# A change to a kernel

A Trainium2 kernel in Tile. Each change is traced through the code before it is run; then its result is given, and at the end why.

## The reference

~~~python
import jax, jax.numpy as jnp
from jax import lax
import numpy as np
D_MODEL = 2048
BATCH = 1
SEQ = 256
DEPTH = 2
CTX_LEN = 256
GRID_W = 64
D_MIX = D_MODEL
HEAD_DIM = 128
ATTN_W = D_MIX // 2
N_HEADS = ATTN_W // HEAD_DIM
N_KV_HEADS = 2
GQA_GROUP = N_HEADS // N_KV_HEADS
KV_W = N_KV_HEADS * HEAD_DIM
POOL_W = D_MIX // 4
POOL_WINDOWS = (2, 4, 8, 16)
POOL_GROUPS = len(POOL_WINDOWS)
POOL_GC = POOL_W // POOL_GROUPS
FOURIER_W = D_MIX - ATTN_W - POOL_W
FOURIER_GROUPS = 4
FOURIER_GC = FOURIER_W // FOURIER_GROUPS
OFF_Q = 0
OFF_K = OFF_Q + ATTN_W
OFF_V = OFF_K + KV_W
OFF_POOL = OFF_V + KV_W
OFF_FOURIER = OFF_POOL + POOL_W
OFF_GATE = OFF_FOURIER + FOURIER_W
IN_W = OFF_GATE + D_MIX
Q_BLOCK = 128
ROPE_THETA = 10000.0
AXIS_ROT = HEAD_DIM // 2
EPS = 1e-6
kernel_name = "hybrid_gqa_pool_fourier_prefix_dit"
def rmsnorm(x, g):
    xf = x.astype(jnp.float32)
    y = xf * lax.rsqrt(jnp.mean(xf * xf, axis=-1, keepdims=True) + EPS)
    return (y * g.astype(jnp.float32)).astype(x.dtype)
def axial_rope_tables(n):
    rows_count = n // GRID_W
    row = jnp.broadcast_to(jnp.arange(rows_count, dtype=jnp.float32)[:, None], (rows_count, GRID_W)).reshape(-1)
    col = jnp.broadcast_to(jnp.arange(GRID_W, dtype=jnp.float32)[None, :], (rows_count, GRID_W)).reshape(-1)
    inv = ROPE_THETA ** (-jnp.arange(0, AXIS_ROT, 2, dtype=jnp.float32) / AXIS_ROT)
    ang = jnp.stack([row[:, None] * inv, col[:, None] * inv], axis=1)
    return jnp.cos(ang), jnp.sin(ang)
def apply_axial_rope(x, cos, sin):
    B, N, H, _ = x.shape
    xr = x.astype(jnp.float32).reshape(B, N, H, 2, 2, AXIS_ROT // 2)
    x1, x2 = xr[..., 0, :], xr[..., 1, :]
    c = cos[None, :, None]
    s = sin[None, :, None]
    out = jnp.stack([x1 * c - x2 * s, x2 * c + x1 * s], axis=-2)
    return out.reshape(B, N, H, HEAD_DIM).astype(x.dtype)
def attend(qg, keys, vals):
    s = jnp.einsum('bqkgd,bskd->bkgqs', qg, keys, preferred_element_type=jnp.float32) * (HEAD_DIM ** -0.5)
    p = jax.nn.softmax(s, axis=-1).astype(vals.dtype)
    return jnp.einsum('bkgqs,bskd->bqkgd', p, vals)
def latent_attention(q, k, v, kc, vc):
    B, N = q.shape[:2]
    keys = jnp.concatenate([kc, k], axis=1)
    vals = jnp.concatenate([vc, v], axis=1)
    nb = N // Q_BLOCK
    qb = q.reshape(B, nb, Q_BLOCK, N_KV_HEADS, GQA_GROUP, HEAD_DIM).transpose(1, 0, 2, 3, 4, 5)
    o = lax.map(lambda qi: attend(qi, keys, vals), qb)
    return o.transpose(1, 0, 2, 3, 4, 5).reshape(B, N, ATTN_W)
def context_attention(qc, kc, vc):
    B, C = qc.shape[:2]
    qg = qc.reshape(B, C, N_KV_HEADS, GQA_GROUP, HEAD_DIM)
    return attend(qg, kc, vc).reshape(B, C, ATTN_W)
def multiscale_pool(u, pool_w, pool_scale):
    B, N, _ = u.shape
    uf = u.astype(jnp.float32).reshape(B, N, POOL_GROUPS, POOL_GC)
    cs = jnp.concatenate([jnp.zeros((B, 1, POOL_GROUPS, POOL_GC), jnp.float32), jnp.cumsum(uf, axis=1)], axis=1)
    t = jnp.arange(N, dtype=jnp.int32)
    outs = []
    for gi, win in enumerate(POOL_WINDOWS):
        lo = jnp.clip(t - win // 2, 0, N - 1)
        hi = jnp.clip(t + (win - win // 2) - 1, 0, N - 1)
        cnt = (hi - lo + 1).astype(jnp.float32)
        csg = cs[:, :, gi]
        win_sum = jnp.take(csg, hi + 1, axis=1) - jnp.take(csg, lo, axis=1)
        outs.append(win_sum / cnt[None, :, None] - uf[:, :, gi])
    pooled = jnp.stack(outs, axis=2).astype(u.dtype)
    y = jnp.einsum('bngc,gcd->bngd', pooled, pool_w).reshape(B, N, POOL_W)
    return y * pool_scale
def fourier_mix(u, fourier_w):
    B, N, _ = u.shape
    uf = u.astype(jnp.float32).reshape(B, N, FOURIER_GROUPS, FOURIER_GC)
    f = jnp.fft.fft2(uf, axes=(1, 3), norm='ortho').real.astype(u.dtype)
    return jnp.einsum('bngc,gcd->bngd', f, fourier_w).reshape(B, N, FOURIER_W)
def split_proj(p):
    return (p[..., OFF_Q:OFF_K], p[..., OFF_K:OFF_V], p[..., OFF_V:OFF_POOL],
            p[..., OFF_POOL:OFF_FOURIER], p[..., OFF_FOURIER:OFF_GATE], p[..., OFF_GATE:])
def merge_branches(att, u_pool, u_four, g, pool_w, pool_scale, fourier_w, w_out):
    mixed = jnp.concatenate([att, multiscale_pool(u_pool, pool_w, pool_scale), fourier_mix(u_four, fourier_w)], axis=-1)
    return (mixed * jax.nn.silu(g)) @ w_out
def setup_inputs(seed: int = 0) -> dict:
    key = jax.random.key(seed)
    ks = jax.random.split(key, 20)
    f32 = jnp.float32
    nrm = lambda k, shape: jax.random.normal(k, shape, f32)
    return {
        "x": nrm(ks[0], (BATCH, SEQ, D_MODEL)),
        "c": nrm(ks[1], (BATCH, D_MODEL)),
        "ctx": nrm(ks[2], (BATCH, CTX_LEN, D_MODEL)),
        "c_ctx": nrm(ks[3], (D_MODEL,)),
        "ada_w": nrm(ks[4], (DEPTH, D_MODEL, 3 * D_MODEL)) * (0.5 * D_MODEL ** -0.5),
        "ada_b": nrm(ks[5], (DEPTH, 3 * D_MODEL)) * 0.01,
        "norm_g": 1.0 + 0.02 * nrm(ks[6], (DEPTH, D_MODEL)),
        "w_in": nrm(ks[7], (DEPTH, D_MODEL, IN_W)) * (D_MODEL ** -0.5),
        "q_norm_g": 1.0 + 0.02 * nrm(ks[8], (DEPTH, HEAD_DIM)),
        "k_norm_g": 1.0 + 0.02 * nrm(ks[9], (DEPTH, HEAD_DIM)),
        "pool_w": nrm(ks[10], (DEPTH, POOL_GROUPS, POOL_GC, POOL_GC)) * (POOL_GC ** -0.5),
        "pool_scale": 1.0 + 0.02 * nrm(ks[11], (DEPTH, POOL_W)),
        "fourier_w": nrm(ks[12], (DEPTH, FOURIER_GROUPS, FOURIER_GC, FOURIER_GC)) * (FOURIER_GC ** -0.5),
        "w_out": nrm(ks[13], (DEPTH, D_MIX, D_MODEL)) * (D_MIX ** -0.5),
        "final_norm_g": 1.0 + 0.02 * nrm(ks[14], (D_MODEL,)),
    }
def reference(x, c, ctx, c_ctx, ada_w, ada_b, norm_g, w_in, q_norm_g, k_norm_g,
              pool_w, pool_scale, fourier_w, w_out, final_norm_g):
    B, N, _ = x.shape
    C = ctx.shape[1]
    cos, sin = axial_rope_tables(N)
    xc = ctx
    for l in range(DEPTH):
        last = l == DEPTH - 1
        shift, scale, gate = jnp.split(jax.nn.silu(c) @ ada_w[l] + ada_b[l], 3, axis=-1)
        shift_c, scale_c, gate_c = jnp.split(jax.nn.silu(c_ctx) @ ada_w[l] + ada_b[l], 3, axis=-1)
        h = rmsnorm(x, norm_g[l]) * (1.0 + scale[:, None]) + shift[:, None]
        hc = rmsnorm(xc, norm_g[l]) * (1.0 + scale_c) + shift_c
        if last:
            pkv = hc @ w_in[l][:, OFF_K:OFF_POOL]
            kc, vc = pkv[..., :KV_W], pkv[..., KV_W:]
        else:
            qc, kc, vc, upc, ufc, gc = split_proj(hc @ w_in[l])
        kc = rmsnorm(kc.reshape(B, C, N_KV_HEADS, HEAD_DIM), k_norm_g[l])
        vc = vc.reshape(B, C, N_KV_HEADS, HEAD_DIM)
        q, k, v, up, uf, g = split_proj(h @ w_in[l])
        q = apply_axial_rope(rmsnorm(q.reshape(B, N, N_HEADS, HEAD_DIM), q_norm_g[l]), cos, sin)
        k = apply_axial_rope(rmsnorm(k.reshape(B, N, N_KV_HEADS, HEAD_DIM), k_norm_g[l]), cos, sin)
        v = v.reshape(B, N, N_KV_HEADS, HEAD_DIM)
        att = latent_attention(q, k, v, kc, vc)
        out = merge_branches(att, up, uf, g, pool_w[l], pool_scale[l], fourier_w[l], w_out[l])
        x_new = x + gate[:, None] * out
        if not last:
            qc = rmsnorm(qc.reshape(B, C, N_HEADS, HEAD_DIM), q_norm_g[l])
            attc = context_attention(qc, kc, vc)
            outc = merge_branches(attc, upc, ufc, gc, pool_w[l], pool_scale[l], fourier_w[l], w_out[l])
            xc = xc + gate_c * outc
        x = x_new
    return rmsnorm(x, final_norm_g)
_drawn_inputs = setup_inputs
def setup_inputs(seed=0):
    import zlib
    import numpy as np
    out = dict(_drawn_inputs(seed))
    spreads = {}
    factors = {'ctx': 5.366,
     'ada_b': 8.0,
     'norm_g': 8.0,
     'q_norm_g': 8.0,
     'k_norm_g': 8.0,
     'pool_scale': 8.0,
     'final_norm_g': 2.787}
    for name, (base, spread) in spreads.items():
        noise = np.random.default_rng([zlib.crc32(name.encode()), seed]).standard_normal(out[name].shape)
        drawn = base * np.exp(spread * noise) if base else spread * noise
        out[name] = __import__('jax').numpy.asarray(drawn.astype(out[name].dtype))
    for name, factor in factors.items():
        out[name] = (out[name] * factor).astype(out[name].dtype)
    return out
~~~

## The kernel

This version passes the check below. Lines that stand in the diff are not repeated here, as marked.

~~~python
import math
from contextlib import ExitStack
import numpy as np
import concourse.bacc as bacc
import concourse.bass as bass
import concourse.tile as tile
from concourse import mybir
from concourse._compat import with_exitstack
from concourse.bass_utils import run_bass_kernel_spmd
F32 = mybir.dt.float32
F32R = mybir.dt.float32r
I32 = mybir.dt.int32
BF16 = mybir.dt.bfloat16
AF = mybir.ActivationFunctionType
ALU = mybir.AluOpType
AX = mybir.AxisListType
P = 128
D = 2048
KT = D // P
N = 256
C = 256
T = N + C
# ... lines 23 to 28 stand in the diff
    ctx: ExitStack,
    tc: tile.TileContext,
    xT: bass.AP,
    vec: bass.AP,
    cb: bass.AP,
    ada0: bass.AP,
    adar: bass.AP,
# ... lines 36 to 41 stand in the diff
    rope: bass.AP,
    band: bass.AP,
    icnt: bass.AP,
    dft: bass.AP,
    cc: bass.AP,
    sel: bass.AP,
    ident: bass.AP,
    out: bass.AP,
):
    nc = tc.nc
    V, S, G, PE = nc.vector, nc.scalar, nc.gpsimd, nc.tensor
    const = ctx.enter_context(tc.tile_pool(name="const", bufs=1))
# ... lines 54 to 67 stand in the diff
        return f"{s}_{count[0]}"
    def t2(s, shape=(P, 512), dt=F32):
        return t2p.tile(list(shape), dt, tag="t2", name=name(s))
    def mmt():
        return mm.tile([P, 512], F32, tag="mm", name=name("mm"))
    def smt():
        return sm.tile([P, 512], F32, tag="sm", name=name("sm"))
    vt = const.tile([P, VW], F32, name="vt")
    nc.sync.dma_start(vt, vec)
    xk = []
    for g in range(4):
        a = ap_.tile([P, 4, T], F32, tag=f"A{g}", name=f"x0_{g}")
        nc.sync.dma_start(a, xT[:, 4 * g : 4 * g + 4])
        xk.append(a)
    idt = const.tile([P, P], F32, name="idt")
    nc.sync.dma_start(idt, ident)
    selt = const.tile([P, 2], F32, name="selt")
    nc.sync.dma_start(selt, sel)
    ones = const.tile([P, P], F32, name="ones")
    V.memset(ones, 1.0)
    epst = const.tile([P, 1], F32, name="epst")
    V.memset(epst, EPS)
    acc = const.tile([P, 64, 2, 2], F32, name="acc")
    V.memset(acc, 0.0)
    ab = [const.tile([P, 2, KT, 2], F32, name=f"ab{l}") for l in range(2)]
    gate = [const.tile([P, KT, 2], F32, name=f"gate{l}") for l in range(2)]
    adab = vt[:, VB : VB + 96]
    ng = vt[:, VG : VG + 32]
    fg = vt[:, VF : VF + 16]
    psc = vt[:, VS : VS + 8]
    def silu(dst, src, tmp):
        S.activation(tmp, src, AF.Tanh, scale=0.5)
        V.tensor_scalar(tmp, tmp, 1.0, 0.5, op0=ALU.add, op1=ALU.mult)
        V.tensor_mul(dst, tmp, src)
    def split(src, hi, lo):
        S.copy(hi, src)
        V.tensor_sub(lo, src, hi.bitcast(F32))
    def wpiece(ap, shape):
        raw = wp.tile(list(shape), F32, tag="raw", name=name("raw"))
        nc.sync.dma_start(raw, ap)
        hi = wp.tile(list(shape), F32R, tag="whi", name=name("whi"))
# ... lines 109 to 124 stand in the diff
                t = t2("cbtmp")
                silu(cbt[:, v, 512 * j : 512 * j + 512], cbt[:, v, 512 * j : 512 * j + 512], t)
# ... lines 127 to 140 stand in the diff
    def fill(n=1):
        for _ in range(n):
            if next(ada, None) is not None:
                done[0] += 1
    def fill_to(n):
        while done[0] < n:
            fill()
    def ada_cols(dst, u0, b0):
        n = KT
        V.tensor_add(dst, acc[:, u0 : u0 + n, 0, :], acc[:, u0 : u0 + n, 1, :])
        V.tensor_add(dst, dst, adab[:, b0 : b0 + n].unsqueeze(2).to_broadcast([P, n, 2]))
# ... lines 152 to 159 stand in the diff
    def rsqrt_small(ss, n, final):
        v = sp.tile([P, n], F32, tag="nv", name=name("nv"))
        V.tensor_scalar(v, ss, 1.0 / P, EPS, op0=ALU.mult, op1=ALU.add)
        y = sp.tile([P, n], F32, tag="ny", name=name("ny"))
        t = sp.tile([P, n], F32, tag="nt", name=name("nt"))
        yi, vi = y.bitcast(I32), v.bitcast(I32)
        V.tensor_scalar(yi, vi, 1, None, op0=ALU.logical_shift_right)
        V.tensor_scalar(yi, yi, -1, 0x5F3759DF, op0=ALU.mult, op1=ALU.add)
        for i in range(3):
            f = final if i == 2 else 1.0
            V.scalar_tensor_tensor(t, v, -0.5 * f, y, op0=ALU.mult, op1=ALU.mult)
            V.tensor_mul(t, t, y)
            V.scalar_tensor_tensor(y, t, 1.5 * f, y, op0=ALU.add, op1=ALU.mult)
        return y
    class H:
# ... lines 175 to 187 stand in the diff
            for j in range(2):
                k = 2 * kk + j
                PE.matmul(a, h.hi[k][:, c], hi[:, j], start=(k == 0), stop=False)
                PE.matmul(a, h.hi[k][:, c], lo[:, j], start=False, stop=False)
                PE.matmul(a, h.lo[k][:, c], hi[:, j], start=False, stop=(k == KT - 1))
    def b_chunk(l, ch, h, ntt, nfill):
        accs = [mmt() for _ in range(ntt)]
        for kk in range(8):
            hi, lo = wpiece(wb[l, ch, kk], (P, 2, 512))
            b_piece(h, accs, kk, hi, lo)
            fill(nfill)
        return accs
    def a_tile(w, h, order, nt, nfill):
        a = mmt()
        for half in range(2):
            hi, lo = wpiece(w[half], (P, 8, P))
            for j in range(8):
                k = order[half * 8 + j]
                st, en = half == 0 and j == 0, half == 1 and j == 7
                PE.matmul(a[:, :nt], hi[:, j], h.hi[k][:, :nt], start=st, stop=False)
                PE.matmul(a[:, :nt], hi[:, j], h.lo[k][:, :nt], start=False, stop=False)
                PE.matmul(a[:, :nt], lo[:, j], h.hi[k][:, :nt], start=False, stop=en)
# ... lines 210 to 219 stand in the diff
        nc.sync.dma_start(pwt, pw[l])
# ... lines 221 to 234 stand in the diff
                V.scalar_tensor_tensor(
# ... lines 236 to 265 stand in the diff
        rt = t2("rope", (P, 2, 2, P))
        nc.sync.dma_start(rt, rope)
        gc = const.tile([P, 2, P], F32, tag="gc", name=name("gc"))
        V.tensor_copy(gc, gt[:, 0:4:2])
        tabs = []
        for w in range(2):
            tb = const.tile([P, 2, 2, P], F32, tag=f"tab{w}", name=name("tab"))
            for i in range(2):
                V.tensor_mul(tb[:, i], rt[:, i], gt[:, 2 * w + i].unsqueeze(1).to_broadcast([P, 2, P]))
            tabs.append(tb)
        return gc, tabs
    def norm_rope(raws, nh, col, tabs, w, final):
        ntt = len(raws)
        ss = sp.tile([P, ntt, nh], F32, tag="ss", name=name("ss"))
        for i, (tt, r) in enumerate(raws):
            sq = t2("sq", (P, nh, P))
            S.activation(sq, r[:, col : col + nh * P].rearrange("p (h d) -> p h d", d=P), AF.Square)
            V.tensor_reduce(ss[:, i], sq, axis=AX.X, op=ALU.add)
        y = rsqrt_small(ss.rearrange("p a b -> p (a b)"), ntt * nh, final)
        gc, tb = tabs[0], tabs[1][w]
        for i, (tt, r) in enumerate(raws):
            qn = t2("qn", (P, nh, P))
            V.tensor_mul(
                qn, r[:, col : col + nh * P].rearrange("p (h d) -> p h d", d=P),
                y[:, i * nh : i * nh + nh].unsqueeze(2).to_broadcast([P, nh, P]),
            )
            qo = t2("qo", (P, nh, P))
            if tt >= 2:
                V.tensor_mul(qo, qn, gc[:, w].unsqueeze(1).to_broadcast([P, nh, P]))
            else:
                tm = t2("tm", (P, nh, P))
                V.tensor_mul(qo, qn, tb[:, 0, tt].unsqueeze(1).to_broadcast([P, nh, P]))
                for hf in range(2):
                    shp = dict(a=2, b=2)
                    src = qn.rearrange("p h (a b c) -> p h a b c", **shp)[:, :, :, 1 - hf]
                    dst = tm.rearrange("p h (a b c) -> p h a b c", **shp)[:, :, :, hf]
                    tab = tb[:, 1, tt].rearrange("p (a b c) -> p a b c", **shp)[:, :, hf].unsqueeze(1).to_broadcast([P, nh, 2, 32])
                    V.tensor_mul(dst, src, tab)
                V.tensor_add(qo, qo, tm)
            yield tt, qo
    def evac_raw(accs):
        res = []
        for tt, a in enumerate(accs):
            r = t2("raw")
# ... lines 310 to 323 stand in the diff
                S.activation(p[:, :nk], s[:, :nk], AF.Exp, bias=nm[:, 0:1], accum_out=nm[:, 1:2])
                V.reciprocal(nm[:, 1:2], nm[:, 1:2])
                V.tensor_scalar(p[:, :nk], p[:, :nk], nm[:, 1:2], None, op0=ALU.mult)
                ps.append(p)
            o = smt()
            for i, kt in enumerate(kts):
# ... lines 330 to 339 stand in the diff
        off = 0 if l == 0 else N
        if l == 0:
            mixed = [None] * 4
            for g in range(4):
# ... lines 344 to 384 stand in the diff
        if l == 0:
            xs = [None] * 4
# ... lines 387 to 468 stand in the diff
    band = np.zeros((4, P, 2, N), np.float32)
    icnt = np.zeros((4, P, N), np.float32)
    for gi, win in enumerate(WINDOWS):
        lo = np.clip(t - win // 2, 0, N - 1)
        hi = np.clip(t + (win - win // 2) - 1, 0, N - 1)
        cnt = hi - lo + 1
        m = ((t[:, None] >= lo[None]) & (t[:, None] <= hi[None])).astype(np.float32)
        m[t, t] -= cnt
        band[gi] = m.reshape(2, P, N).transpose(1, 0, 2)
        icnt[gi] = (1.0 / cnt)[None]
    ang = 2 * np.pi * (np.outer(t, t) % N) / N
    d = np.concatenate([np.cos(ang), np.sin(ang)], 1).astype(np.float32)
    dft = d.reshape(2, P, 512).transpose(1, 0, 2)
    e = np.arange(P)
    an = 2 * np.pi * (np.outer(e, e) % P) / P
    cc = np.stack([np.cos(an), -np.sin(an)], 1).astype(np.float32)
    f4 = np.float32
    inv = (f4(10000.0) ** (-np.arange(0, 64, 2, dtype=f4) / f4(64))).astype(f4)
    row = (t // 64).astype(f4)
    col = (t % 64).astype(f4)
    ag = np.stack([row[:, None] * inv, col[:, None] * inv], 1).astype(f8)
    c4 = np.stack([np.cos(ag), np.cos(ag)], 2).reshape(N, P)
    s4 = np.stack([-np.sin(ag), np.sin(ag)], 2).reshape(N, P)
    rope = np.stack([c4, s4]).astype(f4).reshape(2, 2, P, P).transpose(2, 0, 1, 3)
    sel = np.zeros((P, 2), f4)
    sel[[0, 2], 0] = 1
    sel[[1, 3], 1] = 1
    return dict(rope=rope, band=band, icnt=icnt, dft=dft, cc=cc, sel=sel, ident=np.eye(P, dtype=f4))
def _layout(x, c, ctx, c_ctx, ada_w, ada_b, norm_g, w_in, q_norm_g, k_norm_g, pool_w, pool_scale, fourier_w, w_out, final_norm_g):
    x, c, ctx, c_ctx, ada_w, ada_b, norm_g, w_in, q_norm_g, k_norm_g, pool_w, pool_scale, fourier_w, w_out, final_norm_g = (
        np.asarray(a) for a in (x, c, ctx, c_ctx, ada_w, ada_b, norm_g, w_in, q_norm_g, k_norm_g, pool_w, pool_scale, fourier_w, w_out, final_norm_g)
    )
    def cols(a):
        return a.reshape(-1, P).T
    t = {}
    t["xT"] = np.concatenate([x[0], ctx[0]], 0).T.reshape(KT, P, T).transpose(1, 0, 2)
    cv = np.stack([c[0], c_ctx], 0)
    t["vec"] = np.concatenate(
        [cols(ada_b), cols(norm_g), cols(final_norm_g), cols(pool_scale), cv.reshape(2, KT, P).transpose(2, 1, 0).reshape(P, 2 * KT)], 1
    )
    t["cb"] = np.broadcast_to(cv[None], (P, 2, D))
    a0 = ada_w[0, :, : 2 * D].reshape(8, 2, P, 2, 8, 256)
    t["ada0"] = a0.transpose(4, 0, 2, 1, 3, 5).reshape(8, 8, P, 2, 512)
    ar = np.concatenate([ada_w[0, :, 2 * D :], ada_w[1]], 1)
    t["adar"] = ar.reshape(2, 1024, 64, P).transpose(2, 0, 3, 1)
# ... lines 514 to 519 stand in the diff
        return g.reshape(2, 2, 2, 32)[:, :, ::-1].reshape(2, P)
    gq = np.stack([q_norm_g, sw(q_norm_g), k_norm_g, sw(k_norm_g)], 1)
    t["gqk"] = np.broadcast_to(gq[:, None], (2, P, 4, P))
    t["pw"] = pool_w.transpose(0, 2, 1, 3)
# ... lines 524 to 530 stand in the diff
    feeds, args = {}, {}
    for n in _NAMES:
        a = arrays[n]
        feeds[f"in_{n}"] = a
        args[n] = nc.dram_tensor(f"in_{n}", a.shape, mybir.dt.from_np(a.dtype), kind="ExternalInput").ap()
    args["out"] = nc.dram_tensor("out_0", (P, KT, N), F32, kind="ExternalOutput").ap()
    with tile.TileContext(nc) as tc:
        backbone(tc, **args)
    r = run_bass_kernel_spmd(nc, [feeds], core_ids=[0])
    y = r.results[0]["out_0"]
    return np.ascontiguousarray(y.transpose(2, 1, 0)).reshape(1, N, D)
~~~

## The check

Each version is built for the chip and then run in the instruction-level simulator with its race detector on. The run must end, and the outputs must be finite and agree with the reference within bounds. A version can fail by a data race, a semaphore race, a deadlock, NaN or inf, wrong values, a read of memory that it has not written, or a refusal by the build. The simulator fills memory that was never written with NaN and refuses most reads of bytes that still belong to an earlier tile. Tile gives a tile its slot at its first write; tiles of one tag take their slots in the order in which the code first writes them, while other ready work may be reordered; a deadlock over slots is found when the kernel is built. The race detector takes semaphore waits and drains, with what follows from them, as order. Queue order serves between TensorE's matmuls and transposes, except in the row-tile case below; on another engine it does not order a compute instruction's write after an earlier compute instruction's read, whatever the distance. It also counts as data races, when nothing orders them, two engines on one PSUM bank and 32-partition quadrant, reads included; two matmuls from different row tiles of one tiling mode into one bank and quadrant; and two Pool instructions in which different Q7 cores both read or both write the same 16 partitions, the cores being counted from each operand's start partition. A wait on an engine's compute instruction covers its earlier compute instructions. Most reads of SBUF or PSUM bytes last written under another tensor's name are refused, padding included.

## Change 1, to the kernel above

~~~diff
--- before.py
+++ after.py
@@ -23,6 +23,7 @@
 NH = 8
 EPS = 1e-6
 WINDOWS = (2, 4, 8, 16)
+LOW = -400
 VB, VG, VF, VS, VC, VW = 0, 96, 128, 144, 152, 184
 @with_exitstack
 def backbone(
@@ -36,6 +37,7 @@
     wb: bass.AP,
     wg: bass.AP,
     wo: bass.AP,
+    wgs: bass.AP,
     gqk: bass.AP,
     pw: bass.AP,
     fw: bass.AP,
@@ -54,14 +56,11 @@
     hp = ctx.enter_context(tc.tile_pool(name="hp", bufs=1))
     ap_ = ctx.enter_context(tc.tile_pool(name="ap", bufs=1))
     wp = ctx.enter_context(tc.tile_pool(name="wp", bufs=3))
-    rp = ctx.enter_context(tc.tile_pool(name="rp", bufs=2))
-    t2p = ctx.enter_context(tc.tile_pool(name="t2p", bufs=8))
-    f4p = ctx.enter_context(tc.tile_pool(name="f4p", bufs=3))
-    q8p = ctx.enter_context(tc.tile_pool(name="q8p", bufs=2))
-    kvp = ctx.enter_context(tc.tile_pool(name="kvp", bufs=1))
+    t2p = ctx.enter_context(tc.tile_pool(name="t2p", bufs=9))
     sp = ctx.enter_context(tc.tile_pool(name="sp", bufs=4))
     mm = ctx.enter_context(tc.tile_pool(name="mm", bufs=4, space=bass.MemoryType.PSUM))
     sm = ctx.enter_context(tc.tile_pool(name="sm", bufs=4, space=bass.MemoryType.PSUM))
+    late = {}
     count = [0]
     def name(s):
         count[0] += 1
@@ -109,16 +108,8 @@
         lo = wp.tile(list(shape), F32R, tag="wlo", name=name("wlo"))
         split(raw, hi, lo)
         return hi, lo
-    cs = q8p.tile([P, KT, P], F32R, tag="q8", name="cs")
-    V.memset(cs.bitcast(F32), 0.0)
-    csil = const.tile([P, 2 * KT], F32, name="csil")
-    ctmp = const.tile([P, 2 * KT], F32, name="ctmp")
-    silu(csil, vt[:, VC : VC + 2 * KT], ctmp)
-    csv = csil.rearrange("p (k v) -> p k v", v=2)
-    S.copy(cs[:, :, 0:2], csv)
-    V.tensor_sub(cs[:, :, 2:4], csv, cs[:, :, 0:2].bitcast(F32))
-    cbt = const.tile([P, 2, D], F32, name="cbt")
     def load_cb():
+        cbt = late["cbt"]
         nc.sync.dma_start(cbt, cb)
         for v in range(2):
             for j in range(4):
@@ -127,14 +118,16 @@
     def ada_units():
         for u in range(64):
             for h in range(2):
-                raw = rp.tile([P, 1024], F32, tag="araw", name=name("araw"))
-                nc.sync.dma_start(raw, adar[u, h])
-                for v in range(2 if u < 48 else 1):
-                    junk = rp.tile([P, 1024], BF16, tag="ajunk", bufs=1, name=name("ajunk"))
-                    V.scalar_tensor_tensor(
-                        junk, raw, 1.0, cbt[:, v, 1024 * h : 1024 * h + 1024],
-                        op0=ALU.mult, op1=ALU.mult, accum_out=acc[:, u, h, v : v + 1],
-                    )
+                rp, cbt = late["rp"], late["cbt"]
+                with tc.high_priority(offset=LOW):
+                    raw = rp.tile([P, 1024], F32, tag="araw", name=name("araw"))
+                    nc.sync.dma_start(raw, adar[u, h])
+                    for v in range(2 if u < 48 else 1):
+                        junk = rp.tile([P, 1024], BF16, tag="ajunk", bufs=1, name=name("ajunk"))
+                        V.scalar_tensor_tensor(
+                            junk, raw, 1.0, cbt[:, v, 1024 * h : 1024 * h + 1024],
+                            op0=ALU.mult, op1=ALU.mult, accum_out=acc[:, u, h, v : v + 1],
+                        )
                 yield u
     ada = ada_units()
     done = [0]
@@ -152,8 +145,7 @@
     def scale_cols(dst, l):
         V.tensor_scalar(dst, dst, 1.0, None, op0=ALU.add)
         V.tensor_mul(dst, dst, ng[:, l * KT : (l + 1) * KT].unsqueeze(2).to_broadcast([P, KT, 2]))
-    def rstd_row(ss, nt):
-        r = t2("rstd", (P, nt))
+    def rstd_row(ss, r):
         S.activation(r, ss, AF.Sqrt, bias=epst, scale=1.0 / D)
         V.reciprocal(r, r)
         return r
@@ -175,13 +167,14 @@
         def __init__(self, nt, tag):
             self.hi = [hp.tile([P, nt], F32R, tag=f"hh{k}", name=name(tag + "h")) for k in range(KT)]
             self.lo = [hp.tile([P, nt], F32R, tag=f"hl{k}", name=name(tag + "l")) for k in range(KT)]
-    def make_h(h, k, x, rstd, l):
+    def make_h(h, k, x, rstd, l, vs=(0, 1)):
         xn = t2("xn", (P, T))
-        V.tensor_mul(xn, x, rstd)
-        for v in range(2):
+        al = slice(vs[0] * N, vs[-1] * N + N)
+        V.tensor_mul(xn[:, al], x[:, al], rstd[:, al])
+        for v in vs:
             c = slice(v * N, v * N + N)
             V.tensor_scalar(xn[:, c], xn[:, c], ab[l][:, 1, k, v : v + 1], ab[l][:, 0, k, v : v + 1], op0=ALU.mult, op1=ALU.add)
-        split(xn, h.hi[k], h.lo[k])
+        split(xn[:, al], h.hi[k][:, al], h.lo[k][:, al])
     def b_piece(h, accs, kk, hi, lo):
         for tt, a in enumerate(accs):
             c = slice(tt * P, tt * P + P)
@@ -210,10 +203,15 @@
             fill(nfill)
         return a
     def evac_tok(accs, ntt, ncol=512):
-        u = q8p.tile([P, 4, 512], F32, tag="q8", name=name("u"))
+        hi = late["q8"].tile([P, 4, 512], F32R, tag="q8", name=name("uh"))
+        lo = late["q8"].tile([P, 4, 512], F32R, tag="q8", name=name("ul"))
         for tt in range(ntt):
-            S.copy(u[:, tt], accs[tt])
-        return u
+            split(accs[tt], hi[:, tt], lo[:, tt])
+        return hi, lo
+    def mm3(o, ah, al, bh, bl, start=True, stop=True):
+        PE.matmul(o, ah, bh, start=start, stop=False)
+        PE.matmul(o, ah, bl, start=False, stop=False)
+        PE.matmul(o, al, bh, start=False, stop=stop)
     def pool_branch(l, u, mixed, off, nst):
         nt = nst * N
         pwt = t2("pw", (P, 4, P))
@@ -221,14 +219,20 @@
         for g in range(4):
             bt = t2("band", (P, 2, N))
             nc.sync.dma_start(bt, band[g])
+            br = t2("bandr", (P, 2, N), F32R)
+            S.copy(br, bt)
             it = t2("icnt", (P, N))
             nc.sync.dma_start(it, icnt[g])
             z = smt()
             for s in range(nst):
                 for mt in range(2):
-                    PE.matmul(z[:, s * N : s * N + N], u[:, 2 * s + mt, g * P : g * P + P], bt[:, mt], start=mt == 0, stop=mt == 1)
+                    for i in range(2):
+                        PE.matmul(
+                            z[:, s * N : s * N + N], u[i][:, 2 * s + mt, g * P : g * P + P], br[:, mt],
+                            start=mt == 0 and i == 0, stop=mt == 1 and i == 1,
+                        )
             zs = t2("z", (P, nt))
-            V.tensor_copy(zs, z[:, :nt])
+            S.copy(zs, z[:, :nt])
             y = smt()
             PE.matmul(y[:, :nt], pwt[:, g], zs, start=True, stop=True)
             for s in range(nst):
@@ -236,30 +240,38 @@
                     mixed[2][:, g, off + s * N : off + s * N + N], y[:, s * N : s * N + N], psc[:, l * 4 + g : l * 4 + g + 1], it,
                     op0=ALU.mult, op1=ALU.mult,
                 )
+    def f4(s, shape):
+        return late["f4"].tile(list(shape), F32R, tag="f4", name=name(s))
     def fourier_branch(l, u, mixed, off, nst):
         nt = nst * N
         fwt = t2("fw", (P, 512))
         nc.sync.dma_start(fwt, fw[l])
         cct = t2("cct", (P, 2, P))
         nc.sync.dma_start(cct, cc)
-        dt_ = f4p.tile([P, 2, 512], F32, tag="f4", name=name("dft"))
-        nc.sync.dma_start(dt_, dft)
-        fab = f4p.tile([P, 2, 4, P], F32, tag="f4", name=name("fab"))
+        dr = wp.tile([P, 2, 512], F32, tag="raw", name=name("dft"))
+        nc.sync.dma_start(dr, dft)
+        dh, dl = f4("dh", (P, 2, 512)), f4("dl", (P, 2, 512))
+        split(dr, dh, dl)
+        fh, fl = f4("fh", (P, 2, 512)), f4("fl", (P, 2, 512))
         for i in range(2):
             f = smt()
             PE.matmul(f, cct[:, i], fwt, start=True, stop=True)
-            S.activation(fab[:, i].rearrange("p g d -> p (g d)"), f, AF.Copy, scale=1.0 / math.sqrt(N * P))
+            fs = 1.0 / math.sqrt(N * P)
+            S.activation(fh[:, i], f, AF.Copy, scale=fs)
+            V.scalar_tensor_tensor(fl[:, i], f, fs, fh[:, i].bitcast(F32), op0=ALU.mult, op1=ALU.subtract)
         for g in range(4):
-            pt = f4p.tile([P, 2, nst, N], F32, tag="f4", name=name("pf"))
+            c = slice(g * P, g * P + P)
+            y = smt()
             for s in range(nst):
                 z = smt()
                 for mt in range(2):
-                    PE.matmul(z, u[:, 2 * s + mt, g * P : g * P + P], dt_[:, mt], start=mt == 0, stop=mt == 1)
-                S.copy(pt[:, :, s], z.rearrange("p (i n) -> p i n", i=2))
-            y = smt()
-            for i in range(2):
-                PE.matmul(y[:, :nt], fab[:, i, g], pt[:, i].rearrange("p s n -> p (s n)"), start=i == 0, stop=i == 1)
-            V.tensor_copy(mixed[3][:, g, off : off + nt], y[:, :nt])
+                    mm3(z, u[0][:, 2 * s + mt, c], u[1][:, 2 * s + mt, c], dh[:, mt], dl[:, mt], mt == 0, mt == 1)
+                zh, zl = t2("zh", (P, 512), F32R), t2("zl", (P, 512), F32R)
+                split(z, zh, zl)
+                for i in range(2):
+                    ci = slice(i * N, i * N + N)
+                    mm3(y[:, s * N : s * N + N], fh[:, i, c], fl[:, i, c], zh[:, ci], zl[:, ci], i == 0, i == 1)
+            S.copy(mixed[3][:, g, off : off + nt], y[:, :nt])
     def rope_tables(l):
         gt = t2("gqk", (P, 4, P))
         nc.sync.dma_start(gt, gqk[l])
@@ -310,14 +322,17 @@
             S.copy(r, a)
             res.append((tt, r))
         return res
-    def attention(g, qT, kT, vt_, mixed, off, ntt):
+    def attention(g, qT, kT, vv, mixed, off, ntt):
         for qt in range(ntt):
             kts = range(4) if qt < 2 else range(2, 4)
             k0, nk = kts[0] * P, len(kts) * P
+            c = slice(qt * P, qt * P + P)
+            ck = slice(k0, k0 + nk)
+            cg = slice(g * P, g * P + P)
             ps = []
             for h in range(4):
                 s = smt()
-                PE.matmul(s[:, :nk], qT[:, h, qt * P : qt * P + P], kT[:, g, k0 : k0 + nk], start=True, stop=True)
+                mm3(s[:, :nk], qT[0][:, h, c], qT[1][:, h, c], kT[0][:, g, ck], kT[1][:, g, ck])
                 nm = sp.tile([P, 2], F32, tag="nm", bufs=8, name=name("nm"))
                 V.tensor_reduce(nm[:, 0:1], s[:, :nk], axis=AX.X, op=ALU.max, negate=True)
                 p = t2("p")
@@ -330,10 +345,10 @@
                 tp = smt()
                 for h in range(4):
                     PE.transpose(tp[:, h * P : h * P + P], ps[h][:, i * P : i * P + P], idt)
-                pt = t2("pt")
-                (S.copy if i % 2 else V.tensor_copy)(pt, tp)
-                PE.matmul(o, vt_[:, kt, g * P : g * P + P], pt, start=i == 0, stop=i == len(kts) - 1)
-            V.tensor_copy(mixed[g][:, :, off + qt * P : off + qt * P + P], o.rearrange("p (h n) -> p h n", h=4))
+                ph, pl = t2("pth", (P, 512), F32R), t2("ptl", (P, 512), F32R)
+                split(tp, ph, pl)
+                mm3(o, vv[0][:, kt, cg], vv[1][:, kt, cg], ph, pl, i == 0, i == len(kts) - 1)
+            S.copy(mixed[g][:, :, off + qt * P : off + qt * P + P], o.rearrange("p (h n) -> p h n", h=4))
     def layer(l, h, xs, chunk0):
         nst = 2 if l == 0 else 1
         nt, ntt = nst * N, 2 * nst
@@ -344,41 +359,48 @@
                 mixed[g] = ap_.tile([P, 4, T], F32, tag=f"A{g}", name=name("mix"))
         else:
             mixed = xs
-        accs = chunk0()
+        accs, early = chunk0()
         tabs = rope_tables(l)
         u = evac_tok(accs, ntt)
+        eg = {m: gate_evac(a, nt) for m, a in early.items()}
         pool_branch(l, u, mixed, off, nst)
+        def gated(m, th):
+            mx = mixed[m // 4][:, m % 4, off : off + nt]
+            V.scalar_tensor_tensor(mx, mx, 0.5, th, op0=ALU.mult, op1=ALU.mult)
+        for m, th in eg.items():
+            gated(m, th)
         u = evac_tok(b_chunk(l, 1, h, ntt, 1), ntt)
         fourier_branch(l, u, mixed, off, nst)
         accs = b_chunk(l, 2, h, 4, 1)
-        kraw = evac_raw(accs)
-        kT = kvp.tile([P, 2, T], F32, tag="kT", name=name("kT"))
-        vv = kvp.tile([P, 4, 2 * P], F32, tag="vv", name=name("vv"))
-        for tt, r in kraw:
-            V.tensor_copy(vv[:, tt], r[:, 256:512])
+        kT = f4("kh", (P, 2, T)), f4("kl", (P, 2, T))
+        vv = f4("vh", (P, 4, 2 * P)), f4("vl", (P, 4, 2 * P))
+        kraw = []
+        for tt, a in enumerate(accs):
+            r = t2("kraw", (P, 256))
+            S.copy(r, a[:, 0:256])
+            kraw.append((tt, r))
+            split(a[:, 256:512], vv[0][:, tt], vv[1][:, tt])
         for tt, ko in norm_rope(kraw, 2, 0, tabs, 1, 1.0):
             tp = smt()
             for hh in range(2):
                 PE.transpose(tp[:, hh * P : hh * P + P], ko[:, hh], idt)
-            V.tensor_copy(kT[:, :, tt * P : tt * P + P], tp[:, : 2 * P].rearrange("p (h n) -> p h n", h=2))
+            c = slice(tt * P, tt * P + P)
+            split(tp[:, : 2 * P].rearrange("p (h n) -> p h n", h=2), kT[0][:, :, c], kT[1][:, :, c])
         for g in range(2):
             accs = b_chunk(l, 3 + g, h, ntt, 1)
             qraw = evac_raw(accs)
-            qT = q8p.tile([P, 4, T], F32, tag="q8", name=name("qT"))
+            qT = [late["q8"].tile([P, 4, T], F32R, tag="q8", name=name("qT")) for _ in range(2)]
             for tt, qo in norm_rope(qraw, 4, 0, tabs, 0, P ** -0.5):
                 tp = smt()
                 for hh in range(4):
                     PE.transpose(tp[:, hh * P : hh * P + P], qo[:, hh], idt)
-                S.copy(qT[:, :, tt * P : tt * P + P], tp.rearrange("p (h n) -> p h n", h=4))
+                c = slice(tt * P, tt * P + P)
+                split(tp.rearrange("p (h n) -> p h n", h=4), qT[0][:, :, c], qT[1][:, :, c])
             attention(g, qT, kT, vv, mixed, off, ntt)
         korder = list(range(8, 16)) + list(range(8))
-        for i, m in enumerate(korder):
-            a = a_tile(wg[l, m], h, list(range(KT)), nt, 1)
-            th = t2("th", (P, nt))
-            S.activation(th, a[:, :nt], AF.Tanh, scale=0.5)
-            V.scalar_tensor_tensor(th, th, 1.0, a[:, :nt], op0=ALU.add, op1=ALU.mult)
-            mx = mixed[m // 4][:, m % 4, off : off + nt]
-            V.scalar_tensor_tensor(mx, mx, 0.5, th, op0=ALU.mult, op1=ALU.mult)
+        for m in korder:
+            if m not in eg:
+                gated(m, gate_evac(a_tile(wg[l, m], h, list(range(KT)), nt, 1), nt))
         m = H(nt, "m")
         for k in korder:
             split(mixed[k // 4][:, k % 4, off : off + nt], m.hi[k], m.lo[k])
@@ -387,82 +409,124 @@
             for g in (2, 3, 0, 1):
                 xs[g] = ap_.tile([P, 4, T], F32, tag=f"A{g}", name=name("x1"))
                 nc.sync.dma_start(xs[g], xT[:, 4 * g : 4 * g + 4])
-        g0 = 0 if l == 0 else 48
         fill_to(32 if l == 0 else 128)
-        ada_cols(gate[l], g0, l * 48 + 32)
-        if l == 0:
-            pass
-        accv = t2("ssacc", (P, nt))
-        ss = None
-        for k in range(KT):
-            a = a_tile(wo[l, k], m, korder, nt, 1)
-            for s in range(nst):
+        ada_cols(gate[l], 0 if l == 0 else 48, l * 48 + 32)
+        accv = const.tile([P, nt], F32, tag="accv", name=name("accv"))
+        rstd = const.tile([P, nt], F32, tag="rstd", name=name("rstd"))
+        def finish(k, a, ss_):
+            n0, n1 = ss_[0] * N, ss_[-1] * N + N
+            for s in ss_:
                 x = xs[k // 4][:, k % 4, s * N : s * N + N]
-                V.scalar_tensor_tensor(x, a[:, s * N : s * N + N], gate[l][:, k, s : s + 1], x, op0=ALU.mult, op1=ALU.add)
-            x = xs[k // 4][:, k % 4, :nt]
-            sq = t2("sq", (P, nt))
+                V.scalar_tensor_tensor(x, a[:, s * N - n0 : s * N - n0 + N], gate[l][:, k, s : s + 1], x, op0=ALU.mult, op1=ALU.add)
+            x = xs[k // 4][:, k % 4, n0:n1]
+            sq = t2("sq", (P, nt))[:, n0:n1]
             S.activation(sq, x, AF.Square)
             if k == 0:
-                V.tensor_copy(accv, sq)
+                V.tensor_copy(accv[:, n0:n1], sq)
             elif k < KT - 1:
-                V.tensor_add(accv, accv, sq)
+                V.tensor_add(accv[:, n0:n1], accv[:, n0:n1], sq)
             else:
-                ss = smt()
-                PE.matmul(ss[:, :nt], ones, accv, start=True, stop=False)
-                PE.matmul(ss[:, :nt], ones, sq, start=False, stop=True)
-        return xs, rstd_row(ss[:, :nt], nt)
-    ss = smt()
-    for k in range(KT):
-        sq = t2("sq")
-        S.activation(sq, xk[k // 4][:, k % 4], AF.Square)
-        PE.matmul(ss, ones, sq, start=k == 0, stop=k == KT - 1)
-    rstd = rstd_row(ss, T)
+                ss = smt()[:, : n1 - n0]
+                PE.matmul(ss, ones, accv[:, n0:n1], start=True, stop=False)
+                PE.matmul(ss, ones, sq, start=False, stop=True)
+                rstd_row(ss, rstd[:, n0:n1])
+            if l == 1:
+                S.activation(x, x, AF.Copy, scale=fg[:, k : k + 1])
+        for k in range(KT - nst + 1):
+            finish(k, a_tile(wo[l, k], m, korder, nt, 1), range(nst))
+        if l == 0:
+            k = KT - 1
+            ws = [wpiece(wo[l, k, half], (P, 8, P)) for half in range(2)]
+            for s in range(2):
+                a = mmt()
+                c = slice(s * N, s * N + N)
+                for half, (hi, lo) in enumerate(ws):
+                    for j in range(8):
+                        kk = korder[half * 8 + j]
+                        mm3(a[:, :N], hi[:, j], lo[:, j], m.hi[kk][:, c], m.lo[kk][:, c], half + j == 0, half * 8 + j == 15)
+                finish(k, a, (s,))
+        return xs, rstd
+    def gate_evac(a, nt):
+        th = t2("th", (P, nt))
+        S.activation(th, a[:, :nt], AF.Tanh, scale=0.5)
+        V.scalar_tensor_tensor(th, th, 1.0, a[:, :nt], op0=ALU.add, op1=ALU.mult)
+        return th
     h0 = H(T, "h")
+    NE = 3
     def startup():
-        accs = [mmt() for _ in range(4)]
-        for j in range(8):
-            a = smt()
-            for kk in range(8):
-                hi, lo = wpiece(ada0[j, kk], (P, 2, 512))
+        st = tc.tile_pool(name="st", bufs=8)
+        with st as st:
+            cs = st.tile([P, KT, 32], F32, tag="cs", bufs=1, name="cs")
+            V.memset(cs, 0.0)
+            ctmp = st.tile([P, 2 * KT], F32, tag="ctmp", bufs=1, name="ctmp")
+            cv = vt[:, VC : VC + 2 * KT]
+            S.activation(ctmp, cv, AF.Tanh, scale=0.5)
+            V.tensor_scalar(ctmp, ctmp, 1.0, 0.5, op0=ALU.add, op1=ALU.mult)
+            V.tensor_mul(cs[:, :, 0:2], ctmp.rearrange("p (k v) -> p k v", v=2), cv.rearrange("p (k v) -> p k v", v=2))
+            rstd = st.tile([P, T], F32, tag="rstd", bufs=1, name="rstd0")
+            ss = smt()
+            for k in range(KT):
+                sq = t2("sq")
+                S.activation(sq, xk[k // 4][:, k % 4], AF.Square)
+                PE.matmul(ss, ones, sq, start=k == 0, stop=k == KT - 1)
+            rstd_row(ss, rstd)
+            accs = [mmt() for _ in range(4)]
+            early = {8 + i: smt() for i in range(NE)}
+            for j in range(8):
+                a = smt()
+                for kk in range(8):
+                    raw = st.tile([P, 2, 512], F32, tag="a0", name=name("a0"))
+                    nc.sync.dma_start(raw, ada0[j, kk])
+                    for i in range(2):
+                        k = 2 * kk + i
+                        g = k % 4
+                        PE.matmul(a[32 * g : 32 * g + 32], cs[:, k], raw[:, i], start=k < 4, stop=k >= 12, tile_position=(0, 32 * g))
+                ev = t2("ev")
+                S.copy(ev, a)
+                for q in range(4):
+                    PE.matmul(a[:, 2 * q : 2 * q + 2], ev[:, q * P : q * P + P], selt, start=True, stop=True)
+                for w in range(2):
+                    dst = ab[0][:, w, 2 * j : 2 * j + 2]
+                    b0 = w * KT + 2 * j
+                    V.tensor_add(
+                        dst, a[:, 4 * w : 4 * w + 4].rearrange("p (k v) -> p k v", v=2),
+                        adab[:, b0 : b0 + 2].unsqueeze(2).to_broadcast([P, 2, 2]),
+                    )
+                    if w == 1:
+                        V.tensor_scalar(dst, dst, 1.0, None, op0=ALU.add)
+                        V.tensor_mul(dst, dst, ng[:, 2 * j : 2 * j + 2].unsqueeze(2).to_broadcast([P, 2, 2]))
                 for i in range(2):
-                    k = 2 * kk + i
-                    PE.matmul(a, cs[:, k], hi[:, i], start=k == 0, stop=False)
-                    PE.matmul(a, cs[:, k], lo[:, i], start=False, stop=k == KT - 1)
-            ev = t2("ev")
-            S.copy(ev, a)
-            col = smt()
-            for q in range(4):
-                PE.matmul(col[:, 2 * q : 2 * q + 2], ev[:, q * P : q * P + P], selt, start=True, stop=True)
-            for w in range(2):
-                dst = ab[0][:, w, 2 * j : 2 * j + 2]
-                b0 = w * KT + 2 * j
-                V.tensor_add(
-                    dst, col[:, 4 * w : 4 * w + 4].rearrange("p (k v) -> p k v", v=2),
-                    adab[:, b0 : b0 + 2].unsqueeze(2).to_broadcast([P, 2, 2]),
-                )
-                if w == 1:
-                    V.tensor_scalar(dst, dst, 1.0, None, op0=ALU.add)
-                    V.tensor_mul(dst, dst, ng[:, 2 * j : 2 * j + 2].unsqueeze(2).to_broadcast([P, 2, 2]))
-            for i in range(2):
-                k = 2 * j + i
-                make_h(h0, k, xk[k // 4][:, k % 4], rstd, 0)
-            hi, lo = wpiece(wb[0, 0, j], (P, 2, 512))
-            b_piece(h0, accs, j, hi, lo)
+                    k = 2 * j + i
+                    make_h(h0, k, xk[k // 4][:, k % 4], rstd, 0)
+                hi, lo = wpiece(wb[0, 0, j], (P, 2, 512))
+                b_piece(h0, accs, j, hi, lo)
+                hi, lo = wpiece(wgs[j], (P, 2, NE * P))
+                for i in range(2):
+                    k = 2 * j + i
+                    for e in range(NE):
+                        c = slice(e * P, e * P + P)
+                        mm3(early[8 + e], hi[:, i, c], lo[:, i, c], h0.hi[k], h0.lo[k], k == 0, k == KT - 1)
+        late["q8"] = ctx.enter_context(tc.tile_pool(name="q8p", bufs=2))
+        late["f4"] = ctx.enter_context(tc.tile_pool(name="f4p", bufs=4))
+        late["rp"] = ctx.enter_context(tc.tile_pool(name="rp", bufs=2))
+        cbp = ctx.enter_context(tc.tile_pool(name="cbp", bufs=1))
+        late["cbt"] = cbp.tile([P, 2, D], F32, name="cbt")
         load_cb()
-        return accs
+        return accs, early
     xs, rstd = layer(0, h0, None, startup)
     fill_to(96)
     ada_cols(ab[1][:, 0], 16, 48)
     ada_cols(ab[1][:, 1], 32, 64)
     scale_cols(ab[1][:, 1], 1)
     h1 = H(T, "h")
-    for k in range(KT):
-        make_h(h1, k, xs[k // 4][:, k % 4], rstd, 1)
-    xs, rstd = layer(1, h1, xs, lambda: b_chunk(1, 0, h1, 2, 1))
-    for k in range(KT):
-        o = t2("o", (P, N))
-        V.scalar_tensor_tensor(o, xs[k // 4][:, k % 4, :N], fg[:, k : k + 1], rstd, op0=ALU.mult, op1=ALU.mult)
-        nc.sync.dma_start(out[:, k], o)
+    for v in range(2):
+        for k in range(KT):
+            make_h(h1, k, xs[k // 4][:, k % 4], rstd, 1, (v,))
+    xs, rstd = layer(1, h1, xs, lambda: (b_chunk(1, 0, h1, 2, 1), {}))
+    for g in range(4):
+        o = xs[g][:, :, :N]
+        V.tensor_mul(o, o, rstd.unsqueeze(1).to_broadcast([P, 4, N]))
+        nc.sync.dma_start(out[:, 4 * g : 4 * g + 4], o)
 def _tables():
     f8 = np.float64
     t = np.arange(N)
@@ -514,6 +578,7 @@
     wb = np.concatenate([w_in[:, :, 1536:2560], w_in[:, :, 1024:1536], w_in[:, :, 0:1024]], 2)
     t["wb"] = wb.reshape(2, 8, 2, P, 5, 512).transpose(0, 4, 1, 3, 2, 5)
     t["wg"] = w_in[:, :, 2560:].reshape(2, 2, 8, P, KT, P).transpose(0, 4, 1, 3, 2, 5)
+    t["wgs"] = w_in[0, :, 2560 + 1024 : 2560 + 1024 + 384].reshape(8, 2, P, 384).transpose(0, 2, 1, 3)
     wo = np.concatenate([w_out[:, 1024:], w_out[:, :1024]], 1)
     t["wo"] = wo.reshape(2, 2, 8, P, KT, P).transpose(0, 4, 1, 3, 2, 5)
     def sw(g):
@@ -524,7 +589,7 @@
     t["fw"] = fourier_w.transpose(0, 2, 1, 3).reshape(2, P, 512)
     t.update(_tables())
     return {n: np.ascontiguousarray(a) for n, a in t.items()}
-_NAMES = ["xT", "vec", "cb", "ada0", "adar", "wb", "wg", "wo", "gqk", "pw", "fw", "rope", "band", "icnt", "dft", "cc", "sel", "ident"]
+_NAMES = ["xT", "vec", "cb", "ada0", "adar", "wb", "wg", "wo", "wgs", "gqk", "pw", "fw", "rope", "band", "icnt", "dft", "cc", "sel", "ident"]
 def kernel(**inputs):
     arrays = _layout(**inputs)
     nc = bacc.Bacc("TRN2", target_bir_lowering=False, num_devices=1, dynamic_dma_scratch_size=1024)
~~~

### Trace

1. The hunks in the diff's order.
 - `LOW`, a new argument `wgs`, and the pools: `rp`, `f4p`, `q8p`, `kvp` leave the top, `t2p` grows to 9, `late` appears.
 - `cs` and `cbt` leave the top; `ada_units` takes `rp, cbt` from `late` under a low priority.
 - `rstd_row` takes its destination; `make_h` gains `vs`.
 - `evac_tok` returns an F32R hi/lo pair in tag `q8`; `mm3` is new; the pool and Fourier branches use split operands.
 - Attention and the K/V/Q evacuation use split pairs in `f4` and `q8`.
 - The gates of m = 8..10 are taken early; `finish` splits the last output tile of layer 0 by stream.
 - `startup` is rewritten: pool `st`, fp32 `cs` of 32 columns, four column tiles per bank, `early` banks.
 - The final scaling happens in place; `wgs` joins `_layout` and `_NAMES`.

2. SBUF space, in bytes per partition, for the later phase.
 - `hp` 32 x 2048 = 65536; `ap` 4 x 8192 = 32768; `wp` 9 x 4096 = 36864; `t2p` 9 x 2048 = 18432. Sum 153600.
 - `const`: 736+512+8+512+4+1024+512+256+1024+4096 and `accv`, `rstd` 2 x 2048 give 12780.
 - Late pools: `q8` 16384, `f4` 16384, `rp` 10240, `cbt` 16384, sum 59392.
 - `sp` takes about 1.1 KiB. The total is about 226860, or some 227100 with 32-byte padding.
 - The Trainium skill gives 224 KiB active, 229376 bytes; its usual 16 KiB descriptor scratch is replaced here by `dynamic_dma_scratch_size=1024`. If that is 1024 bytes per partition, 228352 remain. The kernel before the change sums to about 225 KB, above the usual 208 KiB, so the smaller scratch must be in force. The version fits narrowly.
 - During startup `st` holds 8 x 4096 + 2048 + 128 + 2048 = 36992, less than the late pools, and is closed before they open.

3. PSUM slots in `startup`. `mm` has four slots, all held by `accs`. `sm` has four: `ss` is written first and freed by `rstd_row`; then come `a` for j=0, and `early[8]`, `early[9]`, `early[10]`. Does `a` for j=1 find a slot? `early` holds three, and the fourth comes from the previous `a` once its `ab` reads are done. At j=7 the count is the same. `gate_evac` frees the early banks before `pool_branch` calls `smt()`. No cycle.

4. `t2` slots in layer 0. Three `th` tiles stay live through `pool_branch`, and `pwt` makes four. Each g adds `bt`, `br`, `it`, `zs`, reaching eight; the next `bt` is the ninth, and `br` then waits for the old `bt`, released by `S.copy(br, bt)`. Attention holds four `p` tiles plus `ph`, `pl`. The ring moves.

5. The column-tiled matmuls: `PE.matmul(a[32 * g : 32 * g + 32], cs[:, k], raw[:, i], start=k < 4, stop=k >= 12, tile_position=(0, 32 * g))`.
 - `cs[:, k]` is [128, 32], so M = 32 and K = 128: one row tile, four column tiles.
 - k=0 goes to partitions 0-31, k=1 to 32-63, k=2 to 64-95, k=3 to 96-127, each with `start`. k=7 adds into 96-127; k=15 ends that quadrant.
 - Could one quadrant's start clear another's bits? The Trainium skill limits the zero region to the bank and the quadrants written, so each quadrant's group stands alone. Row tiles do not differ, so no PSUM collision arises either.
 - All 128 rows of `a` are written, since columns 2..31 of `cs` are zero from `V.memset(cs, 0.0)`. `S.copy(ev, a)` reads nothing unwritten.

6. What do the rows of `ev` mean now? Only `cs[:, :, 0:2]` is nonzero, so for v in 0, 1 row 32g+v holds the sum over k with k % 4 == g. The wanted total for v=0 is rows 0 + 32 + 64 + 96, and for v=1 rows 1 + 33 + 65 + 97.

7. Which rows does the collapse add? `PE.matmul(a[:, 2 * q : 2 * q + 2], ev[:, q * P : q * P + P], selt, ...)` contracts over the 128 partitions with `selt`, loaded from `sel`. The table is printed and no hunk alters it: `sel[[0, 2], 0] = 1` and `sel[[1, 3], 1] = 1`. It fitted the old `cs`, whose columns 0:2 were the high parts and 2:4 the low parts.
 - In the new layout rows 2 and 3 are zero. Column 0 therefore receives row 0 alone, and column 1 receives row 1 alone.
 - Rows 32, 33, 64, 65, 96, 97 are multiplied by zero. Twelve of the sixteen k blocks are lost, for every j and q.

8. How large is the effect? `ab[0]` gets shift and scale of layer 0 from a quarter of the contraction. With `ada_w` at 0.5 * D^-0.5 and silu inputs of order one, scale and shift have a spread of a few tenths, and about three quarters of their variance is missing. `norm_g` is multiplied by 8, so the scale error is carried into h at large amplitude. Every layer 0 projection is affected, and the context stream's h too. Nothing later corrects this. The values remain finite.

9. Does anything fail earlier? `a[:, 0:8]` is rewritten only after `ev` was copied, an order that Tile draws from the bank accesses. The `mm3` operands are F32R on both sides; the column-tiled and selection operands are F32 on both sides. `S.copy` and `V.tensor_sub` in `split` have at most one PSUM input and are chained through `hi`.

10. The remaining places. `late["rp"]` and `late["cbt"]` are set before the first `fill`, which comes with chunk 1. `wgs` takes columns 2560+1024 on, matching m = 8..10. `finish` covers k 0..14 together and k = 15 by stream in layer 0; `rstd` is written in halves 0:256 and 256:512 before `make_h` reads each. In layer 1, `S.activation(x, x, AF.Copy, scale=fg...)` follows the square that reads x, and the final multiply by `rstd` completes the norm.

11. Ranking. The narrow SBUF sum is a small residual risk of refusal. The stale `sel` table is certain on every schedule and yields finite, wrong modulation in layer 0. The forecast is a run that ends and then disagrees with the reference.

Verdict before the run: it gives wrong values (chance of passing: 4 in 100).

### Result

The version gave wrong values.

~~~text
output 0 (1, 256, 2048): relative error 5.250e-01 (under 2e-2 is asked for); farthest at (0, 173, 532): -13.050081253051758 for 4.0926923751831055
~~~

## Why change 1 failed

Another version passed the same check. Against the failing version:

~~~diff
--- before.py
+++ after.py
@@ -555,8 +555,8 @@
     s4 = np.stack([-np.sin(ag), np.sin(ag)], 2).reshape(N, P)
     rope = np.stack([c4, s4]).astype(f4).reshape(2, 2, P, P).transpose(2, 0, 1, 3)
     sel = np.zeros((P, 2), f4)
-    sel[[0, 2], 0] = 1
-    sel[[1, 3], 1] = 1
+    sel[0::32, 0] = 1
+    sel[1::32, 1] = 1
     return dict(rope=rope, band=band, icnt=icnt, dft=dft, cc=cc, sel=sel, ident=np.eye(P, dtype=f4))
 def _layout(x, c, ctx, c_ctx, ada_w, ada_b, norm_g, w_in, q_norm_g, k_norm_g, pool_w, pool_scale, fourier_w, w_out, final_norm_g):
     x, c, ctx, c_ctx, ada_w, ada_b, norm_g, w_in, q_norm_g, k_norm_g, pool_w, pool_scale, fourier_w, w_out, final_norm_g = (
~~~

The message reports a relative error of 5.250e-01 with finite values. The cause is a host table left behind by a new layout.

In the old kernel, `cs[:, :, 0:2]` held the high parts of silu(c) and `cs[:, :, 2:4]` the low parts. Rows 0 and 2 of the product therefore summed to stream 0, and rows 1 and 3 to stream 1, as `sel[[0, 2], 0] = 1` and `sel[[1, 3], 1] = 1` say.

The change writes only `cs[:, :, 0:2]` and sends block k to `a[32 * g : 32 * g + 32]` with `g = k % 4`. Partial sums for v now stand in rows v, 32+v, 64+v and 96+v, while rows 2 and 3 are zero. The matmul of `ev` with `selt` keeps rows 0 and 1 only, so 4 of 16 k blocks reach `ab[0]`. Layer 0's shift and scale are wrong for both streams.

`sel[0::32, 0] = 1` and `sel[1::32, 1] = 1` add rows 0, 32, 64, 96 and 1, 33, 65, 97. That cures the sum.

The deciding rule comes from the code: the contraction adds exactly the rows that the table marks. A chip would compute the same wrong sum from this table (not run).

The trace in hindsight. The forecast was right. Step 7 decided it, resting on the row layout set out in step 6; its count of twelve lost blocks out of sixteen holds, since row 0 receives k = 0, 4, 8, 12 only.

Recounted: `const` 12780 bytes, the late pools 59392, `st` 36992.

Step 2 partly rested on an inference, that the scratch is 1024 bytes per partition. Both versions were built and run, so the doubt about space is settled for the build. The doubts over slots in steps 3 and 4 are settled for the build, and those over the column-tiled groups in step 5 in the simulator, by the passing version, which changes only `sel`. The trace named no second fault.

To carry over. When a change moves partial sums to other PSUM partitions, for instance into column tiles, list the rows that hold them and compare that list with every selection table or constant operand that later collapses those rows, including tables built on the host.
